# A change to a kernel

A Trainium2 kernel in Tile. Each change is traced through the code before it is run; then its result is given, and at the end why.

## The inputs

From the reference program:

~~~python
D_MODEL = 1024
BATCH = 1
SEQ = 128
DEPTH = 1
DEC_BATCH = 1
DEC_SEQ = 1024
PAST_LEN = 128
GRID_W = 64
N_HEADS_A = 8
HEAD_K = 128
HEAD_V = 128
D_A = N_HEADS_A * HEAD_V
N_GROUPS_B = 4
GROUP_B = 128
D_B = N_GROUPS_B * GROUP_B
CHUNK = 32
EPS = 1e-6
SPLITS = (D_A, 2 * D_A, 3 * D_A, 4 * D_A, 5 * D_A, 5 * D_A + D_B, 5 * D_A + 2 * D_B,
          5 * D_A + 2 * D_B + D_MODEL)
D_IN = 5 * D_A + 2 * D_B + 2 * D_MODEL
kernel_name = "hgrn2_fnet_gated_diffusion_step"
_drawn_inputs = setup_inputs
def setup_inputs(seed: int = 0) -> dict:
    key = jax.random.key(seed)
    ks = jax.random.split(key, 16)
    D = D_MODEL
    f32 = jnp.float32
    return {
        "x_prompt": jax.random.normal(ks[0], (BATCH, SEQ, D), f32),
        "x_sample": jax.random.normal(ks[1], (DEC_BATCH, DEC_SEQ, D), f32),
        "state_hgrn": 0.3 * jax.random.normal(ks[2], (DEC_BATCH, DEPTH, 2, N_HEADS_A, HEAD_K, HEAD_V), f32),
        "c": jax.random.normal(ks[3], (DEC_BATCH, D), f32),
        "c_ctx": jax.random.normal(ks[4], (D,), f32),
        "norm_w": 1.0 + 0.01 * jax.random.normal(ks[5], (DEPTH, D), f32),
        "w_ada": 0.5 * D ** -0.5 * jax.random.normal(ks[6], (DEPTH, D, 3 * D), f32),
        "b_ada": 0.02 * jax.random.normal(ks[7], (DEPTH, 3 * D), f32),
        "w_in": D ** -0.5 * jax.random.normal(ks[8], (DEPTH, D, D_IN), f32),
        "lb_raw": 0.5 * jax.random.normal(ks[9], (DEPTH, 2, D_A), f32),
        "gnorm_w": 1.0 + 0.01 * jax.random.normal(ks[10], (DEPTH, D_A), f32),
        "w_pa": D_A ** -0.5 * jax.random.normal(ks[11], (DEPTH, D_A, D), f32),
        "w_pb": D_B ** -0.5 * jax.random.normal(ks[12], (DEPTH, D_B, D), f32),
        "w_o": D ** -0.5 * jax.random.normal(ks[13], (DEPTH, D, D), f32),
        "final_norm_w": 1.0 + 0.01 * jax.random.normal(ks[14], (D,), f32),
    }
def setup_inputs(seed=0):
    import zlib
    import numpy as np
    out = dict(_drawn_inputs(seed))
    spreads = {}
    factors = {'state_hgrn': 200.0, 'norm_w': 16.872, 'gnorm_w': 200.0, 'final_norm_w': 179.858}
    for name, (base, spread) in spreads.items():
        noise = np.random.default_rng([zlib.crc32(name.encode()), seed]).standard_normal(out[name].shape)
        drawn = base * np.exp(spread * noise) if base else spread * noise
        out[name] = __import__('jax').numpy.asarray(drawn.astype(out[name].dtype))
    for name, factor in factors.items():
        out[name] = (out[name] * factor).astype(out[name].dtype)
    return out
~~~

## The kernel

This version passes the check below. Lines that stand in the diff are not repeated here, as marked.

~~~python
from contextlib import ExitStack
import numpy as np
import concourse.bass as bass
import concourse.tile as tile
from concourse import mybir
from concourse._compat import with_exitstack
from concourse.masks import make_identity
F32 = mybir.dt.float32
F32R = mybir.dt.float32r
I32 = mybir.dt.int32
AF = mybir.ActivationFunctionType
ALU = mybir.AluOpType
PSUM = bass.MemoryType.PSUM
P = 128
D = 1024
KT = D // P
LC = 128
LS = 1024
T = LC + LS
NCH = T // P
TW = 384
NT = T // TW
NH = 8
NG = 4
DEPTH = 1
GRID_W = 64
ROWS = LS // GRID_W
EPS = 1e-6
LEVELS = (1, 2, 4, 8, 16)
def view(ap, off, dims):
    return bass.AP(ap.tensor, ap.offset + off, [list(ap.ap[0])] + [list(d) for d in dims])
@with_exitstack
# ... lines 33 to 52 stand in the diff
    nc.vector.memset(ones, 1.0)
    eps = const.tile([P, 1], F32, name="eps")
    nc.vector.memset(eps, EPS)
    cv = const.tile([P, KT, 2], F32, name="cv")
    nc.sync.dma_start(cv, cvec)
    small = const.tile([P, KT * 2 * 3], F32, name="small")
    nc.sync.dma_start(small[:, 0:16], b_ada_c)
    nc.sync.dma_start(small[:, 16:24], norm_w)
    nc.sync.dma_start(small[:, 24:32], gnorm)
    nc.sync.dma_start(small[:, 32:48], lb_raw)
    b_col, nw_col, gn_col, lb_in = small[:, 0:16], small[:, 16:24], small[:, 24:32], small[:, 32:48]
    m_i = const.tile([P, len(LEVELS), 32], I32, name="m_i")
    nc.sync.dma_start(m_i, masks_i)
    m_d = const.tile([P, 32], F32, name="m_d")
    nc.sync.dma_start(m_d, mask_d)
    lb = const.tile([P, 16], F32, name="lb")
    omlb = const.tile([P, 16], F32, name="omlb")
    lbw = const.tile([P, 4, 16], F32, name="lbw")
    mx, ex, sm, cs = (lbw[:, i, :] for i in range(4))
    nc.vector.tensor_copy(mx, lb_in)
    nc.vector.tensor_tensor(out=ex, in0=lb_in, in1=mx, op=ALU.subtract)
    nc.scalar.activation(ex, ex, AF.Exp)
    nc.vector.reciprocal(sm, ex)
    nc.vector.tensor_tensor(out=cs, in0=ex, in1=sm, op=ALU.mult)
    nc.vector.tensor_tensor(out=lb, in0=cs, in1=cs, op=ALU.subtract)
    nc.vector.tensor_scalar(out=omlb, in0=lb, scalar1=-1.0, scalar2=1.0, op0=ALU.mult, op1=ALU.add)
# ... lines 79 to 97 stand in the diff
        for i, (sh, sl, mh, ml) in enumerate(pairs):
# ... lines 99 to 106 stand in the diff
            mm3(ps, [(hi[:, k, :], lo[:, k, :], h_hi[k][:, ts], h_lo[k][:, ts]) for k in range(KT)])
            evac(t, ts, ps)
    B_Q, B_FF, B_FB, B_ZA, B_U, B_ZB, B_GA, B_GB = 0, 8, 16, 24, 32, 36, 40, 48
    def silu_mul(pool, ps, out, gain=None):
        sg = pool.tile([P, TW], F32, tag="sg", name="sg", bufs=2)
        nc.scalar.activation(sg, ps, AF.Sigmoid)
        if gain is None:
# ... lines 114 to 125 stand in the diff
            lat = xs[k][:, LC:].rearrange("p (r c) -> p r c", c=GRID_W)
            if k < 4:
# ... lines 128 to 159 stand in the diff
            for g, ts in ((0, slice(0, LC)), (1, slice(LC, T))):
                nc.vector.scalar_tensor_tensor(out=xs[k][:, ts], in0=xs[k][:, ts], scalar=ab[:, g:g + 1],
                                               in1=rstd[:, ts], op0=ALU.mult, op1=ALU.mult)
# ... lines 163 to 171 stand in the diff
                mm3(ps, [(h_hi[k][:, cs_], h_lo[k][:, cs_], hi[:, k, :], lo[:, k, :]) for k in range(KT)])
                vo = vp.tile([P, 256], F32, tag="vo", name="vo")
# ... lines 174 to 180 stand in the diff
        nc.sync.dma_start(xd, ctx_dft)
        sd = fc.tile([P, 4, 2, 257], F32, name="sd")
        nc.sync.dma_start(sd, seq_dft)
        sr = fc.tile([1, 257], F32, name="sr")
        nc.sync.dma_start(sr, sign_row)
        for g in range(NG):
            u = fp.tile([P, T], F32, name="u")
            def ev_u(t, ts, ps):
                nc.vector.tensor_copy(u[:, ts], ps)
            project(B_U + g, ev_u)
            zs = fp.tile([P, T], F32, name="zs")
            def ev_z(t, ts, ps):
                silu_mul(fp, ps, zs[:, ts])
            project(B_ZB + g, ev_z)
            yf = fp.tile([P, T], F32, name="yf")
            vc = scan_ps()
            nc.tensor.matmul(vc[:, :2 * P], lhsT=u[:, :LC], rhs=cd, start=True, stop=True)
            vcs = fp.tile([P, 2, P], F32, name="vcs")
            nc.scalar.copy(vcs, vc[:, :2 * P])
            yc = scan_ps()
            for i in range(2):
                nc.tensor.matmul(yc[:, :P], lhsT=vcs[:, i, :], rhs=xd[:, i, :], start=i == 0, stop=i == 1)
            nc.vector.tensor_tensor(out=yf[:, :LC], in0=yc[:, :P], in1=zs[:, :LC], op=ALU.mult)
            pm = fp.tile([P, 2, 513], F32, name="pm")
            ul = u[:, LC:]
            nc.vector.tensor_tensor(out=pm[:, 0, 1:512], in0=ul[:, 1:512], in1=view(u, LC + 1023, [[-1, 511]]), op=ALU.add)
            nc.vector.tensor_tensor(out=pm[:, 1, 1:512], in0=ul[:, 1:512], in1=view(u, LC + 1023, [[-1, 511]]), op=ALU.subtract)
            nc.vector.tensor_copy(pm[:, 0, 0:513:512], ul[:, 0:513:512])
            fo = fp.tile([P, 4, 256], F32, name="fo")
            nc.vector.tensor_tensor(out=fo[:, 0, :], in0=pm[:, 0, 0:256], in1=view(pm, 512, [[-1, 256]]), op=ALU.add)
            nc.vector.tensor_tensor(out=fo[:, 1, :], in0=pm[:, 0, 0:256], in1=view(pm, 512, [[-1, 256]]), op=ALU.subtract)
            nc.vector.tensor_tensor(out=fo[:, 2, 1:256], in0=pm[:, 1, 1:256], in1=view(pm, 513 + 511, [[-1, 255]]), op=ALU.subtract)
            nc.vector.tensor_tensor(out=fo[:, 3, 1:256], in0=pm[:, 1, 1:256], in1=view(pm, 513 + 511, [[-1, 255]]), op=ALU.add)
            nc.vector.memset(fo[:, 2, 0:1], 0.0)
            nc.vector.tensor_copy(fo[:, 3, 0:1], pm[:, 1, 256:257])
            vf = fp.tile([P, 4, 2, P], F32, name="vf")
            for f in range(4):
                ps = scan_ps()
                for i in range(2):
                    nc.tensor.matmul(ps[:, i * P:(i + 1) * P], lhsT=fo[:, f, i * P:(i + 1) * P], rhs=cd[:, f // 2, :],
                                     start=True, stop=True)
                nc.scalar.copy(vf[:, f], ps[:, :2 * P])
            ps = scan_ps()
            nc.tensor.matmul(ps[0:1, :P], lhsT=pm[:, 0, 256:257], rhs=cd[:, 0, :], start=True, stop=True)
            v256 = fp.tile([1, P], F32, name="v256")
            nc.scalar.copy(v256, ps[0:1, :P])
            for odd in range(2):
                n = 256 if odd else 257
                pe, po = scan_ps(), scan_ps()
                for i in range(2):
                    nc.tensor.matmul(pe[:, :n], lhsT=vf[:, odd, i, :], rhs=sd[:, odd, i, :n], start=i == 0,
                                     stop=i == 1 and odd == 1)
                if not odd:
                    nc.tensor.matmul(pe[:, :n], lhsT=v256, rhs=sr, start=False, stop=True)
                for i in range(2):
                    nc.tensor.matmul(po[:, :n], lhsT=vf[:, 2 + odd, i, :], rhs=sd[:, 2 + odd, i, :n], start=i == 0, stop=i == 1)
                os_ = fp.tile([P, 257], F32, name="os_")
                nc.scalar.copy(os_[:, :n], po[:, :n])
                r0 = 0 if odd else 1
                nu = 256 if odd else 255
                nc.vector.tensor_tensor(out=view(yf, LC + odd, [[2, n]]), in0=pe[:, :n], in1=os_[:, :n], op=ALU.subtract)
                nc.vector.tensor_tensor(out=view(yf, LC + 1024 - 2 * r0 - odd, [[-2, nu]]), in0=pe[:, r0:r0 + nu],
# ... lines 243 to 261 stand in the diff
        S = s1.tile([P, 2, KT, P], F32, name="S")
        nc.sync.dma_start(S[:, 0, 0, :], state[0, hd])
        nc.sync.dma_start(S[:, 1, KT - 1, :], state[1, hd])
        for d in range(2):
            def ev_f(t, ts, ps):
                nc.scalar.activation(ff[:, d, ts], ps, AF.Sigmoid)
            project((B_FB if d else B_FF) + hd, ev_f)
            i = d * 8 + hd
            nc.vector.tensor_scalar(out=ff[:, d, :], in0=ff[:, d, :], scalar1=omlb[:, i:i + 1], scalar2=lb[:, i:i + 1],
                                    op0=ALU.mult, op1=ALU.add)
            nc.vector.tensor_scalar(out=kk[:, d, :], in0=ff[:, d, :], scalar1=-1.0, scalar2=1.0, op0=ALU.mult, op1=ALU.add)
        def ev_q(t, ts, ps):
            silu_mul(s2, ps, q[:, ts])
        project(B_Q + hd, ev_q)
# ... lines 276 to 281 stand in the diff
        nc.vector.tensor_tensor(out=k0, in0=kk[:, 0, :], in1=kk[:, 1, :], op=ALU.add)
        a32 = s1.tile([P, NCH, 32], F32, name="a32")
        att = s1.tile([P, NCH, P], F32, name="att")
        kk2 = kk.rearrange("p d t -> p (d t)")
        qq2 = qq.rearrange("p d t -> p (d t)")
        ff2 = ff.rearrange("p d t -> p (d t)")
        def grow(m):
            dims = [[2 * m, T // (2 * m)], [T + m, 2], [1, m]]
            for x, off, step in ((qq2, T + m, -(T + m)), (kk2, m, T - m)):
                xv = view(x, 0, dims)
                nc.vector.tensor_tensor(out=xv, in0=xv, in1=view(ff2, off, [[2 * m, T // (2 * m)], [step, 2], [0, m]]),
                                        op=ALU.mult)
            fv = [view(ff2, o, [[T, 2], [2 * m, T // (2 * m)]]) for o in (0, m)]
            nc.vector.tensor_tensor(out=fv[0], in0=fv[0], in1=fv[1], op=ALU.mult)
        for m in (0,) + LEVELS:
            ps = scan_ps()
            if m:
                km = s2.tile([P, T], F32, name="km")
                dims = [[2 * m, T // (2 * m)], [T + m, 2], [1, m]]
                nc.scalar.copy(km.rearrange("p (b i m) -> p b i m", i=2, m=m), view(kk2, 0, dims))
            for c in range(NCH):
                for j in range(4):
                    t0 = c * P + 32 * j
                    if m == 0:
                        lhsT, rhs = k0[:, t0:t0 + 32], q[:, t0:t0 + 32]
                    else:
                        dims = [[2 * m, 16 // m], [T + m, 2], [1, m]]
                        lhsT, rhs = km[:, t0:t0 + 32], view(qq2, t0, dims)
                    nc.tensor.matmul(ps[32 * j:32 * j + 32, c * 32:c * 32 + 32], lhsT=lhsT, rhs=rhs, start=True, stop=True)
            pv = ps[:, :NCH * 32].rearrange("p (c t) -> p c t", t=32)
            if m == 0:
                nc.vector.tensor_tensor(out=a32, in0=pv, in1=m_d.unsqueeze(1).broadcast_to([P, NCH, 32]), op=ALU.mult)
            else:
                nc.vector.copy_predicated(out=a32, mask=m_i[:, LEVELS.index(m), :].unsqueeze(1).broadcast_to([P, NCH, 32]),
                                          data=pv)
                grow(m)
        ps = scan_ps()
        for c in range(NCH):
            for j in range(4):
                t0, t1 = c * P + 32 * j, c * P + 32 * (j ^ 1)
                nc.tensor.matmul(ps[32 * j:32 * j + 32, c * 32:c * 32 + 32], lhsT=kk[:, j % 2, t0:t0 + 32],
                                 rhs=qq[:, 1 - j % 2, t1:t1 + 32], start=True, stop=True)
        for j in range(4):
            r = slice(32 * j, 32 * j + 32)
            nc.scalar.copy(att[r, :, r], a32[r])
            o = 32 * (j ^ 1)
            nc.scalar.copy(att[r, :, o:o + 32], ps[r, :NCH * 32].rearrange("p (c t) -> p c t", t=32))
        grow(32)
        for c0, c1 in ((0, 5), (5, 9)):
            ps = scan_ps()
            for c in range(c0, c1):
                for j in range(2):
                    t0, t1 = c * P + 64 * j, c * P + 64 * (1 - j)
                    nc.tensor.matmul(ps[64 * j:64 * j + 64, (c - c0) * 64:(c - c0) * 64 + 64], lhsT=kk[:, j, t0:t0 + 64],
                                     rhs=qq[:, 1 - j, t1:t1 + 64], start=True, stop=True)
            for j in range(2):
                r = slice(64 * j, 64 * j + 64)
                nc.scalar.copy(att[r, c0:c1, 64 * (1 - j):64 * (1 - j) + 64],
                               ps[r, :(c1 - c0) * 64].rearrange("p (c t) -> p c t", t=64))
        grow(64)
        ns = s1.tile([P, 2, P], F32, name="ns")
        jobs = [(0, 0), (1, 0)]
        for j in range(KT - 1):
            jobs += [(0, 1 + j), (1, KT - j)]
        for b in range(0, len(jobs), 4):
            kt_ps = scan_ps()
            for n, (d, c) in enumerate(jobs[b:b + 4]):
                nc.tensor.transpose(kt_ps[:, n * P:(n + 1) * P], in_=kk[:, d, c * P:(c + 1) * P], identity=ident)
            kt_sb = s2.tile([P, 4, P], F32, name="kt_sb")
            nc.scalar.copy(kt_sb, kt_ps)
            kv = scan_ps()
            for n, (d, c) in enumerate(jobs[b:b + 4]):
                nc.tensor.matmul(kv[:, n * P:(n + 1) * P], lhsT=kt_sb[:, n, :], rhs=vt[:, c, :], start=True, stop=True)
            for n, (d, c) in enumerate(jobs[b:b + 4]):
                kvn = kv[:, n * P:(n + 1) * P]
                if c == 0:
                    nc.vector.tensor_copy(ns[:, d, :], kvn)
                else:
                    j = c - 1
                    nc.vector.scalar_tensor_tensor(out=S[:, d, j + (-1 if d else 1), :], in0=S[:, d, j, :],
                                                   scalar=ff[:, d, c * P:c * P + 1], in1=kvn, op0=ALU.mult, op1=ALU.add)
        for d in range(2):
            nc.sync.dma_start(new_state[hd, d], ns[:, d, :])
        ss = s2.tile([P, NCH], F32, name="ss")
        o_ps = []
        for g in range(3):
            ps = scan_ps()
            o_ps.append(ps)
            for c in range(3 * g, 3 * g + 3):
                oc = ps[:, (c - 3 * g) * P:(c - 3 * g + 1) * P]
                nc.tensor.matmul(oc, lhsT=att[:, c, :], rhs=vt[:, c, :], start=True, stop=c == 0)
                if c:
                    for d in range(2):
                        nc.tensor.matmul(oc, lhsT=qq[:, 1 - d, c * P:(c + 1) * P], rhs=S[:, d, c - 1, :], start=False,
                                         stop=d == 1)
            sq = s2.tile([P, 3, P], F32, name="sq")
            nc.scalar.activation(sq, ps[:, :TW], AF.Square)
            nc.vector.tensor_reduce(out=ss[:, 3 * g:3 * g + 3], in_=sq, axis=mybir.AxisListType.X, op=ALU.add)
        nc.scalar.activation(ss, ss, AF.Sqrt, bias=eps, scale=1.0 / P)
        nc.vector.reciprocal(ss, ss)
        for g in range(3):
            on = s2.tile([P, 3, P], F32, name="on")
            nc.vector.tensor_tensor(out=on, in0=o_ps[g][:, :TW].rearrange("p (c v) -> p c v", v=P),
                                    in1=ss[:, 3 * g:3 * g + 3].unsqueeze(2).broadcast_to([P, 3, P]), op=ALU.mult)
            yt = scan_ps()
            for c in range(3):
                nc.tensor.transpose(yt[:, c * P:(c + 1) * P], in_=on[:, c, :], identity=ident)
# ... lines 389 to 457 stand in the diff
        for c in range(NCH):
# ... lines 459 to 467 stand in the diff
                pr_ = o2.tile([P, 512], F32, name="pr_")
                for i in range(2):
                    nc.sync.dma_start(pr_[64 * i:64 * i + 64, :], pos_row_t[2 * (c - 1) + i].partition_broadcast(64))
# ... lines 471 to 488 stand in the diff
    freqs = (1.0 / (np.float32(10000.0) ** (np.arange(nf, dtype=f) / f(nf)))).astype(f)
    def emb(n):
        a = np.arange(n, dtype=f)[:, None] * freqs[None, :]
        return np.concatenate([np.sin(a), np.cos(a)], axis=-1).astype(f)
    row, col = emb(ROWS), emb(GRID_W)
    def chan(e):
        return np.ascontiguousarray(e.T.reshape(4, P, -1).transpose(1, 0, 2))
    s = np.arange(P)[:, None] % 32
    t = np.arange(32)[None, :]
    masks = np.stack([((s // m) ^ 1) == (t // m) for m in LEVELS], 1).astype(np.int32)
    mask_d = (s == t).astype(f)
    def trig(fn, n, num):
        return fn(2 * np.pi * (np.asarray(n) % num) / num)
    i = np.arange(P)
    ch = np.stack([trig(np.cos, np.outer(i, i), P), trig(np.sin, np.outer(i, i), P)], 1)
    cx = np.stack([trig(np.cos, np.outer(i, i), P), -trig(np.sin, np.outer(i, i), P)], 1) / P
    tt, r = np.arange(256)[:, None], np.arange(257)[None, :]
    scale = 1.0 / np.sqrt(LS * P)
    sign = np.where(r % 2, -1.0, 1.0) * scale
    tabs = [trig(np.cos, tt * 2 * r, LS), trig(np.cos, tt * (2 * r + 1), LS),
            trig(np.sin, tt * 2 * r, LS), trig(np.sin, tt * (2 * r + 1), LS)]
    tabs = [x * scale for x in tabs]
    tabs[3][0, :] = sign
# ... lines 512 to 518 stand in the diff
    def col(v):
        return v.reshape(-1, P).T
    def blocks(w, width=P):
        kt, n = w.shape[0] // P, w.shape[1] // width
        return w.reshape(kt, P, n, width).transpose(2, 1, 0, 3)
    w = w_in[0]
    A, B = D, D // 2
    names = dict(q=(0, A), ff=(A, 2 * A), fb=(2 * A, 3 * A), vi=(3 * A, 4 * A), zA=(4 * A, 5 * A), u=(5 * A, 5 * A + B),
                 zB=(5 * A + B, 5 * A + 2 * B), gA=(5 * A + 2 * B, 6 * A + 2 * B), gB=(6 * A + 2 * B, 7 * A + 2 * B))
    part = {k: w[:, a:b] for k, (a, b) in names.items()}
    w_ch = np.concatenate([blocks(part[k]) for k in ("q", "ff", "fb", "zA", "u", "zB", "gA", "gB")], 0)
    ada = w_ada[0]
# ... lines 531 to 539 stand in the diff
    import concourse.bacc as bacc
    from concourse.bass_utils import run_bass_kernel_spmd
    arrays = {k: np.ascontiguousarray(v) for k, v in _layout(**{k: np.asarray(v) for k, v in inputs.items()}).items()}
    arrays.update({k: np.ascontiguousarray(v) for k, v in _constants().items()})
    nc = bacc.Bacc("TRN2", target_bir_lowering=False, num_devices=1)
    args = {k: nc.dram_tensor(f"in_{k}", a.shape, mybir.dt.from_np(a.dtype), kind="ExternalInput").ap()
            for k, a in arrays.items()}
    args["y"] = nc.dram_tensor("out_y", (T, D), F32, kind="ExternalOutput").ap()
    args["new_state"] = nc.dram_tensor("out_state", (NH, 2, P, P), F32, kind="ExternalOutput").ap()
    with tile.TileContext(nc) as tc:
        diffusion_step(tc, **args)
    res = run_bass_kernel_spmd(nc, [{f"in_{k}": a for k, a in arrays.items()}], core_ids=[0]).results[0]
    out = res["out_y"]
    st = res["out_state"].transpose(1, 0, 2, 3).reshape(1, 1, 2, NH, P, P)
    return out[:LC].reshape(1, LC, D), out[LC:].reshape(1, LS, D), np.ascontiguousarray(st)
~~~

## The check

Each version is built for the chip and then run in the instruction-level simulator with its race detector on. The run must end, and the outputs must be finite and agree with the reference within bounds. A version can fail by a data race, a semaphore race, a deadlock, NaN or inf, wrong values, a read of memory that it has not written, or a refusal by the build. The simulator fills memory that was never written with NaN and refuses most reads of bytes that still belong to an earlier tile. Tile gives a tile its slot at its first write; tiles of one tag take their slots in the order in which the code first writes them, while other ready work may be reordered; a deadlock over slots is found when the kernel is built.

## Change 1, to the kernel above

~~~diff
--- before.py
+++ after.py
@@ -33,20 +33,28 @@
 def diffusion_step(ctx: ExitStack, tc: tile.TileContext, xT, x_tok, w_ch, w_v, w_ada, w_ada_gt,
                    w_pab, w_o, state, cvec, b_ada_c, b_gt, norm_w, lb_raw, gnorm, fnorm,
                    pos_row_c, pos_col_c, pos_row_t, pos_col_t, masks_i, mask_d, chan_dft, ctx_dft,
-                   seq_dft, sign_row, y, new_state):
+                   seq_dft, sign_row, sel, y, new_state):
     nc = tc.nc
-    const = ctx.enter_context(tc.tile_pool(name="const", bufs=1))
+    def pool(name, bufs, **kw):
+        return tc.tile_pool(name=name, bufs=bufs, reuse_waits="tile", **kw)
+    const = ctx.enter_context(pool("const", 1))
     dram = ctx.enter_context(tc.tile_pool(name="dram", bufs=1, space=bass.MemoryType.DRAM))
-    ps_d = ctx.enter_context(tc.tile_pool(name="ps_d", bufs=3, space=PSUM))
-    ps_s = ctx.enter_context(tc.tile_pool(name="ps_s", bufs=5, space=PSUM))
+    banks = {}
+    def open_psum(dense, scan):
+        stack = ExitStack()
+        banks["d"] = stack.enter_context(pool("ps_d", dense, space=PSUM))
+        banks["s"] = stack.enter_context(pool("ps_s", scan, space=PSUM))
+        return stack
+    psum = open_psum(6, 2)
     v_dr = dram.tile([NH, P, NCH, P], F32, name="v_dr")
     ya_dr = dram.tile([NH, P, T], F32, name="ya_dr")
     yb_dr = dram.tile([NG, P, T], F32, name="yb_dr")
+    gt_dr = dram.tile([2, D], F32, name="gt_dr")
     g_dr = dram.tile([2, KT, P, T], F32, name="g_dr")
     def dense_ps():
-        return ps_d.tile([P, 512], F32, tag="d", name="d_ps")
+        return banks["d"].tile([P, 512], F32, tag="d", name="d_ps")
     def scan_ps():
-        return ps_s.tile([P, 512], F32, tag="s", name="s_ps")
+        return banks["s"].tile([P, 512], F32, tag="s", name="s_ps")
     ident = const.tile([P, P], F32, name="ident")
     make_identity(nc, ident)
     ones = const.tile([P, P], F32, name="ones")
@@ -79,19 +87,28 @@
     sc = const.tile([P, KT, 2], F32, name="sc")
     nc.scalar.activation(sc, cv, AF.Sigmoid)
     nc.vector.tensor_tensor(out=sc, in0=sc, in1=cv, op=ALU.mult)
+    sc32 = const.tile([P, KT, 32], F32, name="sc32")
+    nc.vector.memset(sc32, 0.0)
+    nc.vector.tensor_copy(sc32[:, :, 0:2], sc)
+    sl = const.tile([P, 2], F32, name="sl")
+    nc.sync.dma_start(sl, sel)
+    def gemv(out, wa, n):
+        for k in range(KT):
+            j = k % 4
+            nc.tensor.matmul(out[32 * j:32 * j + 32, :n], lhsT=sc32[:, k, :], rhs=wa[:, k, :], start=k < 4, stop=k >= 4)
     ph1 = ExitStack()
-    hp = ph1.enter_context(tc.tile_pool(name="hp", bufs=1))
-    wp = ph1.enter_context(tc.tile_pool(name="wp", bufs=3))
-    gp = ph1.enter_context(tc.tile_pool(name="gp", bufs=2))
+    hp = ph1.enter_context(pool("hp", 1))
+    wp = ph1.enter_context(pool("wp", 3))
+    gp = ph1.enter_context(pool("gp", 2))
     h_hi = [hp.tile([P, T], F32R, name=f"h_hi{k}") for k in range(KT)]
     h_lo = [hp.tile([P, T], F32R, name=f"h_lo{k}") for k in range(KT)]
-    def load_w(src, n_kt, width, pool, tag, lo_engine=None):
-        raw = pool.tile([P, n_kt, width], F32, tag=tag + "r", name="w_raw", bufs=2)
+    def load_w(src, n_kt, width, pool, raws=2):
+        raw = pool.tile([P, KT, width], F32, tag="wr", name="w_raw", bufs=raws)[:, :n_kt, :]
         nc.sync.dma_start(raw, src)
-        hi = pool.tile([P, n_kt, width], F32R, tag=tag + "h", name="w_hi")
+        hi = pool.tile([P, KT, width], F32R, tag="wh", name="w_hi")[:, :n_kt, :]
         nc.scalar.copy(hi, raw)
-        lo = pool.tile([P, n_kt, width], F32R, tag=tag + "l", name="w_lo")
-        (lo_engine or nc.gpsimd).tensor_tensor(out=lo, in0=raw, in1=hi.bitcast(F32), op=ALU.subtract)
+        lo = pool.tile([P, KT, width], F32R, tag="wl", name="w_lo")[:, :n_kt, :]
+        nc.gpsimd.tensor_tensor(out=lo, in0=raw, in1=hi.bitcast(F32), op=ALU.subtract)
         return hi, lo
     def mm3(out, pairs):
         n = len(pairs)
@@ -99,8 +116,8 @@
             nc.tensor.matmul(out, lhsT=sh, rhs=mh, start=i == 0, stop=False)
             nc.tensor.matmul(out, lhsT=sh, rhs=ml, start=False, stop=False)
             nc.tensor.matmul(out, lhsT=sl, rhs=mh, start=False, stop=i == n - 1)
-    def project(blk, evac):
-        hi, lo = load_w(w_ch[blk], KT, P, wp, "w")
+    def project(blk, evac, w=None):
+        hi, lo = w or load_w(w_ch[blk], KT, P, wp)
         for t in range(NT):
             ts = slice(t * TW, (t + 1) * TW)
             ps = dense_ps()[:, :TW]
@@ -114,12 +131,21 @@
             nc.vector.tensor_tensor(out=out, in0=ps, in1=sg, op=ALU.mult)
         else:
             nc.vector.scalar_tensor_tensor(out=out, in0=ps, scalar=gain, in1=sg, op0=ALU.mult, op1=ALU.mult)
-    with tc.tile_pool(name="st", bufs=1) as st, tc.tile_pool(name="st2", bufs=2) as st2:
-        xs = [st.tile([P, T], F32, name=f"xs{k}") for k in range(KT)]
+    def gate_block(i, j):
+        return (B_GB if i else B_GA) + j
+    def gate(i, j, w=None):
+        def ev(t, ts, ps):
+            go = gp.tile([P, TW], F32, name="go")
+            nc.scalar.activation(go, ps, AF.Sigmoid)
+            nc.sync.dma_start(g_dr[i, j, :, ts], go)
+        project(gate_block(i, j), ev, w)
+    gates = [(i, j) for j in range(KT) for i in range(2)]
+    with pool("st", 1, side="right") as st, pool("st2", 2, side="right") as st2:
         prow = st.tile([P, 4, ROWS], F32, name="prow")
         pcol = st.tile([P, 4, GRID_W], F32, name="pcol")
         nc.sync.dma_start(prow, pos_row_c)
         nc.sync.dma_start(pcol, pos_col_c)
+        xs = [st.tile([P, T], F32, name=f"xs{k}") for k in range(KT)]
         ssum = st.tile([P, T], F32, name="ssum")
         for k in range(KT):
             nc.sync.dma_start(xs[k], xT[:, k, :])
@@ -128,32 +154,42 @@
                 pos = prow[:, k, :].unsqueeze(2).broadcast_to([P, ROWS, GRID_W])
             else:
                 pos = pcol[:, k - 4, :].unsqueeze(1).broadcast_to([P, ROWS, GRID_W])
-            nc.gpsimd.tensor_tensor(out=lat, in0=lat, in1=pos, op=ALU.add)
+            (nc.vector if k % 2 else nc.gpsimd).tensor_tensor(out=lat, in0=lat, in1=pos, op=ALU.add)
             if k == 0:
                 nc.scalar.activation(ssum, xs[k], AF.Square)
-            else:
-                sq = st2.tile([P, T], F32, name="sq")
-                nc.scalar.activation(sq, xs[k], AF.Square)
-                nc.vector.tensor_tensor(out=ssum, in0=ssum, in1=sq, op=ALU.add)
+                continue
+            sq = st2.tile([P, T], F32, name="sq")
+            for ts in [slice(t * TW, (t + 1) * TW) for t in range(NT)] if k == KT - 1 else [slice(0, T)]:
+                nc.scalar.activation(sq[:, ts], xs[k][:, ts], AF.Square)
+                nc.vector.tensor_tensor(out=ssum[:, ts], in0=ssum[:, ts], in1=sq[:, ts], op=ALU.add)
+        ms = scan_ps()
+        for c in range(NCH):
+            nc.tensor.matmul(ms[:, c:c + 1], lhsT=ssum[:, c * P:(c + 1) * P], rhs=ones[:, 0:1], start=True, stop=True)
+        rs = st.tile([P, NCH], F32, name="rs")
+        nc.scalar.activation(rs, ms[:, :NCH], AF.Sqrt, bias=eps, scale=1.0 / D)
+        nc.vector.reciprocal(rs, rs)
         rstd = st.tile([P, T], F32, name="rstd")
         for t in range(NT):
-            ts = slice(t * TW, (t + 1) * TW)
-            ps = scan_ps()[:, :TW]
-            nc.tensor.matmul(ps, lhsT=ones, rhs=ssum[:, ts], start=True, stop=True)
-            nc.scalar.activation(rstd[:, ts], ps, AF.Sqrt, bias=eps, scale=1.0 / D)
-            nc.vector.reciprocal(rstd[:, ts], rstd[:, ts])
+            rb = scan_ps()
+            for c in range(3):
+                dg = st2.tile([P, P], F32, name="dg")
+                nc.vector.tensor_scalar(out=dg, in0=ident, scalar1=rs[:, 3 * t + c:3 * t + c + 1], scalar2=None, op0=ALU.mult)
+                nc.tensor.matmul(rb[:, c * P:(c + 1) * P], lhsT=ones, rhs=dg, start=True, stop=True)
+            nc.scalar.copy(rstd[:, t * TW:(t + 1) * TW], rb[:, :TW])
         for k in range(KT):
+            wa = st2.tile([P, KT, 2 * P], F32, tag="wa", name="wa", bufs=3)
+            nc.sync.dma_start(wa, w_ada[k])
             mod = scan_ps()
+            gemv(mod, wa, 2 * P)
+            md = st2.tile([P, 2 * P], F32, name="md")
+            nc.scalar.copy(md, mod[:, :2 * P])
+            mc = scan_ps()
             for i in range(2):
-                wa = st2.tile([P, KT, P], F32, tag="wa", name="wa", bufs=3)
-                nc.sync.dma_start(wa, w_ada[2 * k + i])
-                for kk in range(KT):
-                    nc.tensor.matmul(mod[:, 2 * i:2 * i + 2], lhsT=wa[:, kk, :], rhs=sc[:, kk, :],
-                                     start=kk == 0, stop=kk == KT - 1)
+                nc.tensor.matmul(mc[:, 2 * i:2 * i + 2], lhsT=md[:, i * P:(i + 1) * P], rhs=sl[:, 0:2], start=True, stop=True)
             ab = st.tile([P, 4], F32, tag=f"ab{k}", name="ab")
-            nc.vector.tensor_scalar(out=ab[:, 0:2], in0=mod[:, 0:2], scalar1=b_col[:, 8 + k:9 + k], scalar2=1.0,
+            nc.vector.tensor_scalar(out=ab[:, 0:2], in0=mc[:, 0:2], scalar1=b_col[:, 8 + k:9 + k], scalar2=1.0,
                                     op0=ALU.add, op1=ALU.add)
-            nc.vector.tensor_scalar(out=ab[:, 2:4], in0=mod[:, 2:4], scalar1=b_col[:, k:k + 1], scalar2=None,
+            nc.vector.tensor_scalar(out=ab[:, 2:4], in0=mc[:, 2:4], scalar1=b_col[:, k:k + 1], scalar2=None,
                                     op0=ALU.add)
             nc.vector.tensor_scalar(out=ab[:, 0:2], in0=ab[:, 0:2], scalar1=nw_col[:, k:k + 1], scalar2=None,
                                     op0=ALU.mult)
@@ -163,9 +199,28 @@
                 nc.scalar.activation(h_hi[k][:, ts], xs[k][:, ts], AF.Identity, bias=ab[:, 2 + g:3 + g])
                 nc.vector.scalar_tensor_tensor(out=h_lo[k][:, ts], in0=xs[k][:, ts], scalar=ab[:, 2 + g:3 + g],
                                                in1=h_hi[k][:, ts].bitcast(F32), op0=ALU.add, op1=ALU.subtract)
-    with tc.tile_pool(name="vp", bufs=2) as vp:
+            if k == 0:
+                early = [load_w(w_ch[gate_block(*g)], KT, P, wp) for g in gates[:2]]
+        for n in range(4):
+            gate(*gates.pop(0), early[n] if n < 2 else None)
+        for n in range(4):
+            wa = st2.tile([P, KT, 2 * P], F32, tag="wa", name="wa", bufs=3)
+            nc.sync.dma_start(wa, w_ada_gt[n])
+            bg = st2.tile([2, 2 * P], F32, name="bg")
+            nc.sync.dma_start(bg, b_gt[n].partition_broadcast(2))
+            mod = scan_ps()
+            gemv(mod, wa, 2 * P)
+            md = st2.tile([P, 2 * P], F32, name="md")
+            nc.scalar.copy(md, mod[:, :2 * P])
+            mr = scan_ps()
+            nc.tensor.matmul(mr[0:2, :2 * P], lhsT=sl[:, 0:2], rhs=md, start=True, stop=True)
+            nc.vector.tensor_tensor(out=bg, in0=bg, in1=mr[0:2, :2 * P], op=ALU.add)
+            nc.sync.dma_start(gt_dr[:, n * 2 * P:(n + 1) * 2 * P], bg)
+    psum.close()
+    psum = open_psum(3, 5)
+    with pool("vp", 2, side="right") as vp:
         for pr in range(NH // 2):
-            hi, lo = load_w(w_v[pr], KT, 256, vp, "v")
+            hi, lo = load_w(w_v[pr], KT, 256, vp)
             for c in range(NCH):
                 cs_ = slice(c * P, (c + 1) * P)
                 ps = dense_ps()[:, :256]
@@ -174,7 +229,7 @@
                 nc.vector.tensor_copy(vo, ps)
                 for i in range(2):
                     nc.sync.dma_start(v_dr[2 * pr + i, :, c, :], vo[:, i * P:(i + 1) * P])
-    with tc.tile_pool(name="fc", bufs=1) as fc, tc.tile_pool(name="fp", bufs=2) as fp:
+    with pool("fc", 1, side="right") as fc, pool("fp", 2, side="right") as fp:
         cd = fc.tile([P, 2, P], F32, name="cd")
         nc.sync.dma_start(cd, chan_dft)
         xd = fc.tile([P, 2, P], F32, name="xd")
@@ -243,19 +298,13 @@
                                         in1=os_[:, r0:r0 + nu], op=ALU.add)
             nc.vector.tensor_tensor(out=yf[:, LC:], in0=yf[:, LC:], in1=zs[:, LC:], op=ALU.mult)
             nc.sync.dma_start(yb_dr[g], yf)
-    s1 = ph1.enter_context(tc.tile_pool(name="s1", bufs=1))
-    s2 = ph1.enter_context(tc.tile_pool(name="s2", bufs=2))
-    def gate(i, j):
-        def ev(t, ts, ps):
-            go = gp.tile([P, TW], F32, name="go")
-            nc.scalar.activation(go, ps, AF.Sigmoid)
-            nc.sync.dma_start(g_dr[i, j, :, ts], go)
-        project((B_GB if i else B_GA) + j, ev)
-    def head(hd):
+    sc_pools = ExitStack()
+    s1 = sc_pools.enter_context(pool("s1", 1, side="right"))
+    s2 = sc_pools.enter_context(pool("s2", 2, side="right"))
+    def head_project(hd):
         ff = s2.tile([P, 2, T], F32, name="ff", bufs=1)
         kk = s1.tile([P, 2, T], F32, name="kk")
-        qq = s1.tile([P, 2, T], F32, name="qq")
-        q = s2.tile([P, T], F32, name="q")
+        q = s2.tile([P, T], F32, name="q", bufs=1)
         gz = s2.tile([P, T], F32, name="gz")
         vt = s2.tile([P, NCH, P], F32, name="vt")
         nc.sync.dma_start(vt, v_dr[hd])
@@ -276,6 +325,9 @@
         def ev_za(t, ts, ps):
             silu_mul(s2, ps, gz[:, ts], gn_col[:, hd:hd + 1])
         project(B_ZA + hd, ev_za)
+        return ff, kk, q, gz, vt, S
+    def head_scan(hd, ff, kk, q, gz, vt, S):
+        qq = s1.tile([P, 2, T], F32, name="qq")
         for d in range(2):
             nc.vector.tensor_tensor(out=qq[:, 1 - d, :], in0=q, in1=ff[:, d, :], op=ALU.mult)
         k0 = s1.tile([P, T], F32, name="k0")
@@ -389,69 +441,72 @@
             yo = s2.tile([P, TW], F32, name="yo")
             nc.vector.tensor_tensor(out=yo, in0=yt[:, :TW], in1=gz[:, g * TW:(g + 1) * TW], op=ALU.mult)
             nc.sync.dma_start(ya_dr[hd, :, g * TW:(g + 1) * TW], yo)
-    for hd in range(NH):
-        head(hd)
-        gate(0, hd)
-        gate(1, hd)
+    for hd in range(NH - 1):
+        head_scan(hd, *head_project(hd))
+        for _ in range(2):
+            if gates:
+                gate(*gates.pop(0))
+    last = head_project(NH - 1)
     ph1.close()
-    mp = ctx.enter_context(tc.tile_pool(name="mp", bufs=1))
-    merged = [mp.tile([P, T], F32, name=f"mg{j}") for j in range(KT)]
     NK = NH + NG
-    with tc.tile_pool(name="yp", bufs=1) as yp, tc.tile_pool(name="y2", bufs=2) as y2:
-        y_hi, y_lo = [], []
-        for k in range(NK):
-            yr = y2.tile([P, T], F32, name="yr")
-            nc.sync.dma_start(yr, ya_dr[k] if k < NH else yb_dr[k - NH])
-            hi = yp.tile([P, T], F32R, name=f"yh{k}")
-            lo = yp.tile([P, T], F32R, name=f"yl{k}")
-            nc.scalar.copy(hi, yr)
-            nc.vector.tensor_tensor(out=lo, in0=yr, in1=hi.bitcast(F32), op=ALU.subtract)
-            y_hi.append(hi)
-            y_lo.append(lo)
+    mp = ctx.enter_context(pool("mp", 1))
+    merged = mp.tile([P, KT, T], F32, name="merged")
+    ph2 = ExitStack()
+    y2 = ph2.enter_context(pool("y2", 2))
+    def load_y(yp, src, k):
+        yr = y2.tile([P, T], F32, tag="yr", name="yr", bufs=1)
+        nc.sync.dma_start(yr, src)
+        hi = yp.tile([P, T], F32R, name=f"yh{k}")
+        lo = yp.tile([P, T], F32R, name=f"yl{k}")
+        nc.scalar.copy(hi, yr)
+        nc.vector.tensor_tensor(out=lo, in0=yr, in1=hi.bitcast(F32), op=ALU.subtract)
+        return hi, lo
+    def branch(i, j, ks, ys):
+        hi, lo = load_w(w_pab[j, :, ks.start:ks.stop, :], len(ks), P, y2, raws=1)
+        gs = y2.tile([P, T], F32, name="gs")
+        nc.sync.dma_start(gs, g_dr[i, j])
+        for t in range(NT):
+            ts = slice(t * TW, (t + 1) * TW)
+            ps = dense_ps()[:, :TW]
+            mm3(ps, [(hi[:, k, :], lo[:, k, :], ys[k][0][:, ts], ys[k][1][:, ts]) for k in range(len(ks))])
+            if i == 1:
+                nc.vector.tensor_tensor(out=merged[:, j, ts], in0=gs[:, ts], in1=ps, op=ALU.mult)
+            else:
+                nc.vector.tensor_tensor(out=gs[:, ts], in0=gs[:, ts], in1=ps, op=ALU.mult)
+                nc.gpsimd.tensor_tensor(out=merged[:, j, ts], in0=merged[:, j, ts], in1=gs[:, ts], op=ALU.add)
+    ypb_stack = ExitStack()
+    ypb = ypb_stack.enter_context(pool("ypb", 1))
+    yb = [load_y(ypb, yb_dr[g], g) for g in range(NG)]
+    head_scan(NH - 1, *last)
+    for j in range(KT):
+        branch(1, j, range(NH, NK), yb)
+    ypb_stack.close()
+    sc_pools.close()
+    wo = []
+    def load_wo(p, k):
+        wr = y2.tile([P, T], F32, tag="yr", name="wr", bufs=1)
+        nc.sync.dma_start(wr[:, :D], w_o[k])
+        hi = p.tile([P, D], F32R, name=f"wh{k}")
+        lo = p.tile([P, D], F32R, name=f"wl{k}")
+        nc.scalar.copy(hi, wr[:, :D])
+        nc.gpsimd.tensor_tensor(out=lo, in0=wr[:, :D], in1=hi.bitcast(F32), op=ALU.subtract)
+        wo.append((hi, lo))
+    n_woa = 6
+    woa = ph2.enter_context(pool("woa", 1))
+    with pool("ypa", 1, side="right") as ypa:
+        ya = [load_y(ypa, ya_dr[k], k) for k in range(NH)]
         for j in range(KT):
-            hi, lo = load_w(w_pab[j], NK, P, y2, "w")
-            for t in range(NT):
-                ts = slice(t * TW, (t + 1) * TW)
-                gs = y2.tile([P, 2, TW], F32, name="gs")
-                for i in range(2):
-                    nc.sync.dma_start(gs[:, i, :], g_dr[i, j, :, ts])
-                for i, ks in enumerate((range(NH), range(NH, NK))):
-                    ps = dense_ps()[:, :TW]
-                    mm3(ps, [(hi[:, k, :], lo[:, k, :], y_hi[k][:, ts], y_lo[k][:, ts]) for k in ks])
-                    nc.vector.tensor_tensor(out=gs[:, i, :], in0=gs[:, i, :], in1=ps, op=ALU.mult)
-                nc.vector.tensor_tensor(out=merged[j][:, ts], in0=gs[:, 0, :], in1=gs[:, 1, :], op=ALU.add)
-    with tc.tile_pool(name="op", bufs=1) as op, tc.tile_pool(name="o2", bufs=2) as o2:
+            branch(0, j, range(NH), ya)
+            if 0 < j <= n_woa:
+                load_wo(woa, j - 1)
+    with pool("op", 1, side="right") as op, pool("o2", 2, side="right") as o2:
+        for k in range(n_woa, KT):
+            load_wo(op, k)
         gt = op.tile([P, 2, D], F32, name="gt")
-        bg = op.tile([P, D], F32, name="bg")
-        nc.sync.dma_start(bg, b_gt.partition_broadcast(P))
+        for g in range(2):
+            nc.sync.dma_start(gt[:, g, :], gt_dr[g].partition_broadcast(P))
         fw = op.tile([P, D], F32, name="fw")
         nc.sync.dma_start(fw, fnorm.partition_broadcast(P))
-        acc = op.tile([P, 2, D], F32, name="acc")
-        for k in range(KT):
-            wg = o2.tile([P, D], F32, name="wg")
-            nc.sync.dma_start(wg, w_ada_gt[k])
-            for g in range(2):
-                if k == 0:
-                    nc.vector.tensor_scalar(out=acc[:, g, :], in0=wg, scalar1=sc[:, k, g:g + 1], scalar2=None, op0=ALU.mult)
-                else:
-                    nc.vector.scalar_tensor_tensor(out=acc[:, g, :], in0=wg, scalar=sc[:, k, g:g + 1], in1=acc[:, g, :],
-                                                   op0=ALU.mult, op1=ALU.add)
-        for g in range(2):
-            for n in range(2):
-                ns_ = slice(n * 512, (n + 1) * 512)
-                ps = scan_ps()
-                nc.tensor.matmul(ps, lhsT=ones, rhs=acc[:, g, ns_], start=True, stop=True)
-                nc.vector.tensor_tensor(out=gt[:, g, ns_], in0=ps, in1=bg[:, ns_], op=ALU.add)
-        wo_hi, wo_lo = [], []
-        for k in range(KT):
-            wr = o2.tile([P, D], F32, name="wr")
-            nc.sync.dma_start(wr, w_o[k])
-            hi = op.tile([P, D], F32R, name=f"wh{k}")
-            lo = op.tile([P, D], F32R, name=f"wl{k}")
-            nc.scalar.copy(hi, wr)
-            nc.vector.tensor_tensor(out=lo, in0=wr, in1=hi.bitcast(F32), op=ALU.subtract)
-            wo_hi.append(hi)
-            wo_lo.append(lo)
         pc = op.tile([P, 512], F32, name="pc")
         for i in range(2):
             nc.sync.dma_start(pc[64 * i:64 * i + 64, :], pos_col_t)
@@ -459,9 +514,10 @@
             cs_ = slice(c * P, (c + 1) * P)
             mh = o2.tile([P, KT, P], F32R, name="mh")
             ml = o2.tile([P, KT, P], F32R, name="ml")
-            for k in range(KT):
-                nc.scalar.copy(mh[:, k, :], merged[k][:, cs_])
-                nc.gpsimd.tensor_tensor(out=ml[:, k, :], in0=merged[k][:, cs_], in1=mh[:, k, :].bitcast(F32), op=ALU.subtract)
+            for ks in [slice(k, k + 1) for k in range(KT)] if c == 0 else [slice(0, KT)]:
+                nc.scalar.copy(mh[:, ks, :], merged[:, ks, cs_])
+                nc.gpsimd.tensor_tensor(out=ml[:, ks, :], in0=merged[:, ks, cs_], in1=mh[:, ks, :].bitcast(F32),
+                                        op=ALU.subtract)
             xr = o2.tile([P, D], F32, name="xr")
             nc.sync.dma_start(xr, x_tok[cs_, :])
             if c:
@@ -471,18 +527,25 @@
                 nc.gpsimd.tensor_tensor(out=xr[:, :512], in0=xr[:, :512], in1=pr_, op=ALU.add)
                 nc.gpsimd.tensor_tensor(out=xr[:, 512:], in0=xr[:, 512:], in1=pc, op=ALU.add)
             xo = o2.tile([P, D], F32, name="xo")
+            sq = o2.tile([P, D], F32, name="sq")
+            s_ = o2.tile([P, 4], F32, name="s_")
             for n in range(2):
                 ns_ = slice(n * 512, (n + 1) * 512)
                 ps = dense_ps()
-                mm3(ps, [(mh[:, k, :], ml[:, k, :], wo_hi[k][:, ns_], wo_lo[k][:, ns_]) for k in range(KT)])
+                mm3(ps, [(mh[:, k, :], ml[:, k, :], wo[k][0][:, ns_], wo[k][1][:, ns_]) for k in range(KT)])
                 nc.vector.tensor_tensor(out=xo[:, ns_], in0=ps, in1=gt[:, 1 if c else 0, ns_], op=ALU.mult)
                 nc.vector.tensor_tensor(out=xo[:, ns_], in0=xo[:, ns_], in1=xr[:, ns_], op=ALU.add)
-            s_ = o2.tile([P, 2], F32, name="s_")
-            nc.scalar.activation(xr, xo, AF.Square, accum_out=s_[:, 0:1])
-            nc.scalar.activation(s_[:, 1:2], s_[:, 0:1], AF.Sqrt, bias=eps, scale=1.0 / D)
-            nc.vector.reciprocal(s_[:, 1:2], s_[:, 1:2])
-            nc.vector.scalar_tensor_tensor(out=xo, in0=xo, scalar=s_[:, 1:2], in1=fw, op0=ALU.mult, op1=ALU.mult)
-            nc.sync.dma_start(y[cs_, :], xo)
+                nc.scalar.activation(sq[:, ns_], xo[:, ns_], AF.Square, accum_out=s_[:, n:n + 1])
+            nc.vector.tensor_tensor(out=s_[:, 2:3], in0=s_[:, 0:1], in1=s_[:, 1:2], op=ALU.add)
+            nc.scalar.activation(s_[:, 3:4], s_[:, 2:3], AF.Sqrt, bias=eps, scale=1.0 / D)
+            nc.vector.reciprocal(s_[:, 3:4], s_[:, 3:4])
+            for n in range(2):
+                ns_ = slice(n * 512, (n + 1) * 512)
+                nc.vector.scalar_tensor_tensor(out=xo[:, ns_], in0=xo[:, ns_], scalar=s_[:, 3:4], in1=fw[:, ns_],
+                                               op0=ALU.mult, op1=ALU.mult)
+                nc.sync.dma_start(y[cs_, ns_], xo[:, ns_])
+    ph2.close()
+    psum.close()
 def _constants():
     f = np.float32
     nf = D // 4
@@ -512,7 +575,7 @@
     seq = np.stack([x.reshape(2, P, 257) for x in tabs]).transpose(2, 0, 1, 3)
     return dict(pos_row_c=chan(row), pos_col_c=chan(col), pos_row_t=row, pos_col_t=col, masks_i=masks, mask_d=mask_d,
                 chan_dft=ch.astype(f), ctx_dft=cx.astype(f), seq_dft=np.ascontiguousarray(seq).astype(f),
-                sign_row=sign.astype(f))
+                sign_row=sign.astype(f), sel=(i[:, None] % 32 == np.arange(2)[None, :]).astype(f))
 def _layout(x_prompt, x_sample, state_hgrn, c, c_ctx, norm_w, w_ada, b_ada, w_in, lb_raw, gnorm_w, w_pa, w_pb, w_o,
             final_norm_w):
     x = np.concatenate([x_prompt[0], x_sample[0]], 0)
@@ -531,9 +594,9 @@
     sh, scl = blocks(ada[:, :D]), blocks(ada[:, D:2 * D])
     return dict(
         xT=x.T.reshape(KT, P, T).transpose(1, 0, 2), x_tok=x, w_ch=w_ch, w_v=blocks(part["vi"], 256),
-        w_ada=np.stack([scl, sh], 1).reshape(2 * KT, P, KT, P), w_ada_gt=ada[:, 2 * D:].reshape(KT, P, D),
+        w_ada=np.concatenate([scl, sh], 3), w_ada_gt=blocks(ada[:, 2 * D:], 2 * P),
         w_pab=blocks(np.concatenate([w_pa[0], w_pb[0]], 0)), w_o=w_o[0].reshape(KT, P, D), state=state_hgrn[0, 0],
-        cvec=np.stack([col(c_ctx), col(c[0])], 2), b_ada_c=col(b_ada[0, :2 * D]), b_gt=b_ada[0, 2 * D:],
+        cvec=np.stack([col(c_ctx), col(c[0])], 2), b_ada_c=col(b_ada[0, :2 * D]), b_gt=b_ada[0, 2 * D:].reshape(4, 2 * P),
         norm_w=col(norm_w[0]), lb_raw=np.concatenate([col(lb_raw[0, 0]), col(lb_raw[0, 1])], 1), gnorm=col(gnorm_w[0]),
         fnorm=final_norm_w)
 def kernel(**inputs):
~~~

### Trace

1. The hunks, in order.
   - Signature gains `sel`. Pools gain `reuse_waits="tile"` and some get `side="right"`. PSUM becomes reopenable (6+2, later 3+5). `gt_dr` is new.
   - `sc32`, `sl` and `gemv` are new. `load_w` uses fixed-size tiles and slices; `project` takes preloaded weights.
   - `gate` moves up. The norm goes through `ms`, `rs`, `dg`, `rb`. Modulation goes through `gemv`, `md`, `mc`. Two early weight loads and four early gates are added, with `gt_dr` computed there.
   - `head` splits into `head_project` and `head_scan`; `q` drops to one buffer.
   - Merge becomes `branch`, with `merged` one tile; `wo` loads move into `woa` and `op`. The output tail uses `sq`, a four-column `s_`, and half-row stores.
   - Host layouts: `sel`, `w_ada`, `w_ada_gt`, `b_gt`.

2. `gemv`: is any partial sum lost? For k=0..3 the output is quadrant k with `start=k < 4`; k=4..7 returns to quadrants 0..3 with start false. Four groups are open at once in one bank. The Trainium skill's PSUM page says `first_mm` clears the bank only on the quadrants the matmul writes, and that groups in different quadrants are independent. M is 32, so each fills exactly one quadrant. k=4 adds onto k=0 and k=7 onto k=3. All matmuls use K=128, so there is no pair of row tiles in one bank. `md` copies all 128 rows, all written. `sc32` is zeroed by `memset` before columns 0:2 arrive, so rows 32j+2..31 hold zeros.

3. Reduction by `sl`: `sel` is 1 where p%32 equals g. `mc[:, 2i:2i+2]` = md block transposed times `sl`, giving [128,2], the sum over four quadrants per condition. The second i starts with `start=True` and clears bits only, so columns 0:2 keep their finished data. `concatenate([scl, sh], 3)` gives [8,P,KT,256], scale first; `mc[:, 0:2]` takes `b_col[:, 8 + k]`, the scale bias. It matches.

4. `gt_dr`: `blocks(..., 2*P)` gives (4,P,KT,256), and `b_gt` is (4,256). `mr[0:2, :256]` is `sl` transposed times `md`, M=2. `bg` holds the bias on two partitions and is added once. The stores cover columns 0:256 up to 768:1024. The read `gt_dr[g].partition_broadcast(P)` comes much later, and the DRAM tile carries its dependency as `v_dr` does. `cvec` puts c_ctx first, matching `gt[:, 1 if c else 0, ...]`.

5. Norm: `ms[:, c:c+1]` contracts `ssum` over channels, so each of nine columns holds 128 token sums. `rs` is sqrt then reciprocal. For t=0 the columns are 0..2, for t=2 they are 6..8. `ones` times diag(rs) repeats rs[token] on every partition. `rb[:, :TW]` is fully written before the copy. With k=7 the square and add go in three `ts` slices, covering 0..1151. The `continue` at k=0 comes after the position add.

6. Slots with two scan banks: `mod` is released after the `md` copy, `mc` after the two `ab` operations; neither waits for a third scan tile. `wh` has three slots; `early` holds two until gates (0,0) and (1,0), and gate (0,1) takes the third. `wr` has two, released by the copy and the subtraction. Could the early pair block its own consumers? Those bring no new weights, so no cycle forms. Pop order equals `gates[:2]`.

7. Gates: 16 in all, 4 popped early, 12 left for 7 heads with two tries each and an `if gates`. All run before `ph1.close()`. `branch` therefore finds every `g_dr[i, j]` written.

8. Heads: `q`, `ff`, `kk`, `S` have one slot. `head_project(hd+1)` follows `head_scan(hd)` in code, so each slot waits only on earlier readers. The evacuation of q may hold a dense bank, but the scan uses the other pool and drains by itself. `qq` is first written in `head_scan` from the returned `q` and `ff`. Head 7 is projected before `ph1.close()`, and its scan touches only `s1`, `s2`, scan banks and constants.

9. SBUF totals need bytes. s1: 9216+8192+9216+4608+1152+4608+1024=38016. s2: ff 9216, q 4608, gz 9216, vt 9216, sg 3072, km 9216, kt_sb 4096, ss 128, sq, on and yo 3072 each: 57984. hp 73728, wp 8192+24576=32768, gp 3072. Constants: about 3584. Sum 209152, against about 208 KiB: about 3,700 free. The last-head phase: merged 36864, y2 34304 (yr 4608, wr 4096, wh and wl 16384, gs 9216), ypb 36864, scan pools 96000, constants 3584: 207616. Both fit. The ypa phase comes to about 197.6 kB, the output phase to about 200 kB.

10. Pool nesting: left goes const, hp/wp/gp, close, mp, y2, ypb, close, woa; right goes st, vp, fc/fp, s1/s2, ypa, op/o2. Each side closes last-in first-out. PSUM is 8 banks both times, and the first pair closes before the second opens. What `reuse_waits` does inside is not printed; it can only be taken at its name.

11. Merge: `branch(1, j)` writes `merged[:, j, ts]` for all j before `branch(0, j)` adds. The GpSimd add has only SBUF operands; the PSUM operand stays on VectorE. Weights: `w_pab[j, :, 8:12, :]` fills 4 of 8 raw blocks, and every reader uses the same `:n_kt` slice, so no unwritten half is read. `ya_dr[7]` is stored by `head_scan` before `load_y` reads it. `yr` has one slot, shared by `load_y` and `load_wo` in code order; each is freed by its copy and subtraction.

12. `wo`: j=1..6 loads 0..5 into `woa`, then 6 and 7 into `op`; list order equals k. Output: `accum_out` lands in `s_` columns 0 and 1, is summed into 2, then root and reciprocal in 3, all written before they are read. c==0 fills `mh` by k, the rest in one instruction; `merged[:, ks, cs_]` has matching shape. `y[cs_, ns_]` covers both halves.

13. The riskiest new access is the four interleaved accumulation groups in one bank, closed by `out[32 * j:32 * j + 32, :n]` with the quadrant-wide zero region. Next is the space of the head phase, about 3,700 bytes under the limit. No fault followed from any step; the remaining doubt lies with the pool options. The forecast is that the check is met.

Verdict before the run: it passes the check (chance of passing: 83 in 100).

### Result

The version passed the check.

## Why change 1 passed

A near version read memory that it had not written, or went out of bounds:

~~~text
RuntimeError: Attempt to read data for sbuf tensor h_hi1_119 (id: 20) accessed memory that's uninitialized
~~~

From that version to this one:

~~~diff
--- before.py
+++ after.py
@@ -117,6 +117,6 @@
             nc.tensor.matmul(out, lhsT=sh, rhs=ml, start=False, stop=False)
             nc.tensor.matmul(out, lhsT=sl, rhs=mh, start=False, stop=i == n - 1)
-    def project(blk, evac):
-        hi, lo = load_w(w_ch[blk], KT, P, wp)
+    def project(blk, evac, w=None):
+        hi, lo = w or load_w(w_ch[blk], KT, P, wp)
         for t in range(NT):
             ts = slice(t * TW, (t + 1) * TW)
@@ -132,10 +132,12 @@
         else:
             nc.vector.scalar_tensor_tensor(out=out, in0=ps, scalar=gain, in1=sg, op0=ALU.mult, op1=ALU.mult)
-    def gate(i, j):
+    def gate_block(i, j):
+        return (B_GB if i else B_GA) + j
+    def gate(i, j, w=None):
         def ev(t, ts, ps):
             go = gp.tile([P, TW], F32, name="go")
             nc.scalar.activation(go, ps, AF.Sigmoid)
             nc.sync.dma_start(g_dr[i, j, :, ts], go)
-        project((B_GB if i else B_GA) + j, ev)
+        project(gate_block(i, j), ev, w)
     gates = [(i, j) for j in range(KT) for i in range(2)]
     with pool("st", 1, side="right") as st, pool("st2", 2, side="right") as st2:
@@ -199,8 +201,7 @@
                                                in1=h_hi[k][:, ts].bitcast(F32), op0=ALU.add, op1=ALU.subtract)
             if k == 0:
-                for _ in range(2):
-                    gate(*gates.pop(0))
-        for _ in range(2):
-            gate(*gates.pop(0))
+                early = [load_w(w_ch[gate_block(*g)], KT, P, wp) for g in gates[:2]]
+        for n in range(4):
+            gate(*gates.pop(0), early[n] if n < 2 else None)
         for n in range(4):
             wa = st2.tile([P, KT, 2 * P], F32, tag="wa", name="wa", bufs=3)
~~~

The easiest place to break is the start of the gates. `gate` calls `project`, whose `mm3` reads `h_hi[k][:, ts], h_lo[k][:, ts]` for all eight k. The writers are the `nc.scalar.activation(h_hi[k][:, ts], ...)` and the `h_lo` line in the last loop over k, one k per trip. Here trip k == 0 only runs `early = [load_w(w_ch[gate_block(*g)], KT, P, wp) for g in gates[:2]]`, which reads `w_ch` and writes `wp` tiles. The matmuls start in `for n in range(4):` after the loop, when all sixteen h tiles have their writers earlier in the code.

The near version ran `gate(*gates.pop(0))` twice inside `if k == 0:`. At that point only `h_hi[0]` and `h_lo[0]` had been written, so the k = 1 term read a tile whose writer came later in the code. The message names `h_hi1_119` as uninitialized, which is that tile; the reader is likely a matmul of that early `mm3`, as the message names no instruction.

The deciding rule is from the code and the message: Tile orders a read after writes that stand before it, so a later write cannot supply it.

The trace in hindsight. No step decided it: the write of `h_hi` and `h_lo` before the four early gates was never traced. Step 6 tested only the weight slots of the early pair, and step 13 ranked the interleaved groups in `gemv` as riskiest; those closures stand.

One false step. Step 8 says the last scan "touches only `s1`, `s2`, scan banks and constants"; `head_scan` also stores to `new_state[hd, d]` and `ya_dr`, as step 11 itself uses.

The sums of step 9 recount to 209152 and 207616, with about 3,700 free; its constants rest partly on rounding. Step 10 left `reuse_waits` open, and the pass settles that for the build and simulator alone; a chip run is not run.

To carry over. When work is hoisted into a loop that fills a list of tiles trip by trip, check that the hoisted part reads no list element that a later trip writes; here loading weights could move up and the matmuls over all k could not.
